# A change to a kernel

A Trainium2 kernel in Tile. Each change is traced through the code before it is run; then its result is given, and at the end why.

## The inputs

From the reference program:

~~~python
D_MODEL = 1024
BATCH = 1
SEQ = 512
DEPTH = 2
GRID_W = 64
CTX_LEN = 256
EPS = 1e-6
NEG_INF = -1e30
D_A = 512
CONV_A = 31
H_B = 8
DH_B = 64
D_B = H_B * DH_B
NA_ROWS = 8
NA_COLS = 16
H_C = 4
DK_C = 128
DV_C = 128
D_CQK = H_C * DK_C
D_CV = H_C * DV_C
SHORT_CONV = 4
SC_PAD_L = SHORT_CONV // 2
SC_PAD_R = SHORT_CONV - 1 - SC_PAD_L
CHUNK = 64
ROPE_BASE = 10000.0
N_BRANCH = 3
D_FF = 2816
FFN_CONV = 3
N_IN = 2 * D_A + 3 * D_B + 2 * D_CQK + 2 * D_CV + 4 * H_C + N_BRANCH * D_MODEL
kernel_name = "hybrid_conv_na_gdn_flow_block"
_drawn_inputs = setup_inputs
def setup_inputs(seed: int = 0) -> dict:
    key = jax.random.key(seed)
    ks = jax.random.split(key, 32)
    f32 = jnp.float32
    def nrm(k, shape, scale):
        return jax.random.normal(k, shape, f32) * scale
    def gain(k, shape):
        return 1.0 + 0.02 * jax.random.normal(k, shape, f32)
    a_init = jax.random.uniform(ks[17], (DEPTH, 2, H_C), f32, 1.0, 16.0)
    dt = jnp.exp(jax.random.uniform(ks[18], (DEPTH, 2, H_C), f32, math.log(1e-3), math.log(1e-1)))
    return {
        "x": nrm(ks[0], (BATCH, SEQ, D_MODEL), 1.0),
        "c": nrm(ks[1], (BATCH, D_MODEL), 1.0),
        "ctx": nrm(ks[2], (BATCH, CTX_LEN, D_MODEL), 1.0),
        "c_ctx": nrm(ks[3], (D_MODEL,), 1.0),
        "ada_w": nrm(ks[4], (DEPTH, D_MODEL, 6 * D_MODEL), 0.5 * D_MODEL ** -0.5),
        "ada_b": nrm(ks[5], (DEPTH, 6 * D_MODEL), 0.01),
        "norm1_g": gain(ks[6], (DEPTH, D_MODEL)),
        "norm2_g": gain(ks[7], (DEPTH, D_MODEL)),
        "w_in": nrm(ks[8], (DEPTH, D_MODEL, N_IN), D_MODEL ** -0.5),
        "conv_a_w": nrm(ks[9], (DEPTH, CONV_A, D_A), CONV_A ** -0.5),
        "conv_a_b": nrm(ks[10], (DEPTH, D_A), 0.01),
        "ln_a_g": gain(ks[11], (DEPTH, D_A)),
        "ln_a_b": nrm(ks[12], (DEPTH, D_A), 0.01),
        "qn_g": gain(ks[13], (DEPTH, DH_B)),
        "kn_g": gain(ks[14], (DEPTH, DH_B)),
        "rpb": nrm(ks[15], (DEPTH, H_B, 2 * NA_ROWS - 1, 2 * NA_COLS - 1), 0.1),
        "conv_c_w": nrm(ks[16], (DEPTH, SHORT_CONV, 2 * D_CQK + D_CV), SHORT_CONV ** -0.5),
        "a_log": jnp.log(a_init),
        "dt_bias": dt + jnp.log(-jnp.expm1(-dt)),
        "onorm_g": gain(ks[19], (DEPTH, DV_C)),
        "w_branch": nrm(ks[20], (DEPTH, N_BRANCH, D_A, D_MODEL), D_A ** -0.5),
        "w_out": nrm(ks[21], (DEPTH, D_MODEL, D_MODEL), D_MODEL ** -0.5),
        "ffn_up": nrm(ks[22], (DEPTH, D_MODEL, 2 * D_FF), D_MODEL ** -0.5),
        "ffn_conv_w": nrm(ks[23], (DEPTH, FFN_CONV, 2 * D_FF), FFN_CONV ** -0.5),
        "ffn_conv_b": nrm(ks[24], (DEPTH, 2 * D_FF), 0.01),
        "ffn_down": nrm(ks[25], (DEPTH, D_FF, D_MODEL), D_FF ** -0.5),
    }
def setup_inputs(seed=0):
    import zlib
    import numpy as np
    out = dict(_drawn_inputs(seed))
    spreads = {}
    factors = {'ctx': 2.889,
     'ada_b': 3.936,
     'norm1_g': 8.0,
     'norm2_g': 6.403,
     'conv_a_b': 64.0,
     'ln_a_g': 64.0,
     'ln_a_b': 200.0,
     'qn_g': 8.0,
     'kn_g': 8.0,
     'rpb': 30.149,
     'onorm_g': 8.0,
     'ffn_conv_b': 23.761}
    for name, (base, spread) in spreads.items():
        noise = np.random.default_rng([zlib.crc32(name.encode()), seed]).standard_normal(out[name].shape)
        drawn = base * np.exp(spread * noise) if base else spread * noise
        out[name] = jnp.asarray(drawn.astype(out[name].dtype))
    for name, factor in factors.items():
        out[name] = (out[name] * factor).astype(out[name].dtype)
    return out
~~~

## The kernel

This version passes the check below. Parts that the changes do not touch are left out, as marked.

~~~python
from collections import deque
from contextlib import ExitStack
import numpy as np
import concourse.bass as bass
import concourse.tile as tile
from concourse import mybir
F32 = mybir.dt.float32
F32R = mybir.dt.float32r
I32 = mybir.dt.int32
AF = mybir.ActivationFunctionType
ALU = mybir.AluOpType
AX = mybir.AxisListType
PSUM = bass.MemoryType.PSUM
DRAM = bass.MemoryType.DRAM
NL, NX, NT = 512, 256, 768
DEPTH = 2
EPS = 1e-6
NEG = -1e30
GW = 64
NFF = 22
FF_PARTS = ((0, 7), (7, 14), (14, 22))
WCOL = 1088
LAST_PARTS = ((("c", 0, 256),), (("l", 0, 512),))
CV_AT = ((0, 12, 24, 36), (0, 10, 20, 30))
TAPS_END = (8, 8)
# ... lines 26 to 34 stand in the diff
for _n, _c in _PAR:
    P_OFF[_n] = (P_N, P_N + _c)
    P_N += _c
def _rsqrt(nc, sm, x, n, name):
    V = nc.vector
    w = 128 if n > 24 else 24
    bf = 1 if w == 128 else 2
    t = sm.tile([128, w], F32, tag=f"rs{w}t", name=name + "t", bufs=bf)[:, :n]
    y = sm.tile([128, w], F32, tag=f"rs{w}{name}", name=name + "y", bufs=bf)[:, :n]
    V.tensor_scalar(t.bitcast(I32), x.bitcast(I32), 1, None, ALU.arith_shift_right)
    V.tensor_scalar(y.bitcast(I32), t.bitcast(I32), -1, 0x5F3759DF, ALU.mult, ALU.add)
    for _ in range(3):
        V.tensor_mul(t, y, y)
        V.scalar_tensor_tensor(t, t, -0.5, x, ALU.mult, ALU.mult)
        V.scalar_tensor_tensor(y, t, 1.5, y, ALU.add, ALU.mult)
    return y
class Net:
    def __init__(self, tc, A, out, dbg=None):
        self.tc, self.nc, self.A, self.out, self.dbg = tc, tc.nc, A, out, dbg
        self.queue, self.live, self.primed = deque(), None, None
# ... lines 55 to 57 left out
    def run(self):
        tc, nc, A = self.tc, self.nc, self.A
        with ExitStack() as es:
            pool = lambda n, b, **k: es.enter_context(tc.tile_pool(name=n, bufs=b, **k))
            self.cst = pool("cst", 1)
            self.act = pool("act", 1)
            self.wp = pool("wp", 3)
            self.sm = pool("sm", 2)
            self.tp = pool("tp", 2)
            self.pm = pool("pm", 4, space=PSUM)
            self.pb = pool("pb", 4, space=PSUM)
            self.dr = pool("dr", 1, space=DRAM)
            self.ada_setup()
            kc = self.cst.tile([128, K_N], F32, name="kc")
            nc.sync.dma_start(kc, A["kc"])
            self.kc = kc
            self.ident = kc[:, K_ID:K_ID + 128]
            self.nrm = self.cst.tile([128, 96], F32, name="nrm")
            self.par = self.cst.tile([128, DEPTH, P_N], F32, name="par")
            self.xsrc = {"l": A["xT"], "c": A["cxT"]}
            self.open_zx()
            self.x = {"l": [], "c": []}
            parts = (("l", 0, NL), ("c", 0, NX))
            def load_x(s, n):
                for k in range(8):
                    t = self.zx.tile([128, n], F32, tag=f"z{s}{k}", name=f"x{s}{k}")
                    nc.sync.dma_start(t, self.xsrc[s][k])
# ... lines 85 to 91 stand in the diff
                load_x("c", NX)
                ada[1]()
                st[parts[1]] = self.norm_stat(self.x, parts[1])
                self.h = self.new_h()
                for i in range(2):
                    if i:
                        ada[2]()
                        ada[3]()
# ... lines 100 to 102 left out
                for i in range(2):
                    ada[4 + 2 * i]()
                    ada[5 + 2 * i]()
                    for p in parts:
                        self.norm_shift(0, self.x, self.h, p, 0, 4 * i, 4 * i + 4)
                nc.sync.dma_start(self.par[:, 1], A["par"][1])
            for l in range(DEPTH):
                self.layer(l)
    def open_zx(self):
        self.zes = ExitStack()
        self.zx = self.zes.enter_context(self.tc.tile_pool(name="zx", bufs=1, side="right"))
    def p(self, l, name):
        a, b = P_OFF[name]
        return self.par[:, l, a:b]
    def bank(self, name="b"):
        return self.pb.tile([128, 512], F32, tag="b", name=name)
    def acc(self, name="m"):
        return self.pm.tile([128, 512], F32, tag="m", name=name)
    def raw(self, src, n):
        r = self.wp.tile([128, WCOL], F32, tag="raw", name="raw", bufs=2)
        self.nc.sync.dma_start(r[:, :n], src)
        return r
    def wunit(self, src, n):
        r = self.raw(src, n)
        hi = self.wp.tile([128, WCOL], F32R, tag="whi", name="whi")
        lo = self.wp.tile([128, WCOL], F32R, tag="wlo", name="wlo")
        self.nc.scalar.copy(hi[:, :n], r[:, :n])
# ... lines 130 to 144 left out
    def pair_tiles(self, s, k):
        n = NL if s == "l" else NX
        hi = self.act.tile([128, n], F32R, tag=f"h{s}{k}", name=f"h{s}{k}")
        lo = self.act.tile([128, n], F32R, tag=f"o{s}{k}", name=f"o{s}{k}")
        return hi, lo
# ... lines 150 to 196 stand in the diff
            g[:, k0:k1, :], self.mc[l][:, 8 * which + k0:8 * which + k1, :], 1.0,
            self.p(l, gname)[:, k0:k1].unsqueeze(2).to_broadcast([128, k1 - k0, 2]), ALU.add, ALU.mult)
        return g
    def new_h(self, streams=(("l", NL), ("c", NX))):
        return {s: [self.pair_tiles(s, k) for k in range(8)] for s, _ in streams}
    def norm_stat(self, x, part):
        nc, kc = self.nc, self.kc
# ... lines 204 to 206 left out
        ps = self.bank("nps")
        for k in range(8):
            sq = self.tp.tile([128, 512], F32, tag="t1", name="sq")
            nc.scalar.activation(sq[:, :n], x[s][k][:, a:e], AF.Square)
            g = 32 * (k % 4)
            nc.tensor.matmul(ps[g:g + 32, :n], kc[:, K_S1024:K_S1024 + 32], sq[:, :n], start=k < 4, stop=k >= 4)
        pe = self.tp.tile([128, 512], F32, tag="t0", name="npe")
        nc.scalar.copy(pe[:, :n], ps[:, :n])
        p2 = self.bank("nps2")
        for g in range(4):
            nc.tensor.matmul(p2[32 * g:32 * g + 32, :q], kc[:, K_S32:K_S32 + 32], pe[:, q * g:q * g + q],
                             start=True, stop=True)
        ms = self.sm.tile([128, 128], F32, tag="ms", name="ms", bufs=1)
        nc.vector.tensor_scalar(ms[:, :q], p2[:, :q], EPS, None, ALU.add)
        r = _rsqrt(nc, self.sm, ms[:, :q], q, "nr")
        rb = self.bank("nrb")
        for g in range(4):
            nc.tensor.matmul(rb[:, q * g:q * g + q], self.ident[:, 32 * g:32 * g + 1].to_broadcast([128, 128]), r,
# ... lines 225 to 232 left out
    def norm_shift(self, l, t, h, part, shift, k0, k1):
# ... lines 234 to 236 left out
        for k in range(k0, k1):
            hi, lo = h[s][k]
            sh = self.mc[l][:, 8 * shift + k, r_:r_ + 1]
            nc.scalar.activation(hi[:, a:e], t[s][k][:, a:e], AF.Identity, bias=sh)
            nc.vector.scalar_tensor_tensor(lo[:, a:e], t[s][k][:, a:e], sh, hi.bitcast(F32)[:, a:e], ALU.add, ALU.subtract)
    def norm_apply(self, l, x, h, part, rb, gain, shift):
        s = part[0]
        for k in range(8):
            t = {s: {k: self.tp.tile([128, 512], F32, tag="t1", name="nt")[:, :x[s][k].shape[1]]}}
            self.norm_scale(t, x, part, rb, gain, k, k + 1)
            self.norm_shift(l, t, h, part, shift, k, k + 1)
    def layer(self, l):
        nc, tc = self.nc, self.tc
        last = l == DEPTH - 1
        self.l, self.last = l, last
        dr = lambda n, sh: self.dr.tile(sh, F32, tag=n, name=n)
        self.d_ya, self.d_yc = dr("ya", [4, 128, NT]), dr("yc", [4, 128, NT])
        self.d_na = [dr(f"na{i}", [NT, 512]) for i in range(3)]
        self.d_sg, self.d_mg = dr("sg", [NT, 512]), dr("mg", [24, 128, NT])
        self.d_row = dr("row", [48, 128])
        self.d_ca, self.d_cy = dr("ca", [4, 128, NT]), dr("cy", [4, 128, NT])
        self.d_tok = {n: dr("tok" + n, [4, 128, 6, 128]) for n in "kv"}
        self.d_e = [dr(f"e{i}", [4, 24, 1024]) for i in range(3)]
        self.zes.close()
# ... lines 261 to 272 stand in the diff
                for i, p in enumerate(CV_AT[l]):
# ... lines 274 to 280 stand in the diff
                self.live = None
                with tc.tile_pool(name=f"gdn{l}", bufs=1) as self.gp:
                    self.marks = []
                    for pr in range(2):
                        self.gdn_core(pr)
            while self.na_left:
                self.fill(0.1)
            taps = [f for c in range(4) for f in self.conv_a_taps(c)]
# ... lines 289 to 295 stand in the diff
            yc, yb = self.merge_prep(2, 0), self.merge_prep(1, 1)
            self.merge(2, yc, True)
# ... lines 298 to 319 stand in the diff
            if self.live is None:
                self.live = q.popleft()
                if self.live is not self.primed:
                    next(self.live)
                self.primed = q[0] if q else None
                if q:
                    next(q[0])
            try:
                us -= next(self.live)
            except StopIteration:
                self.live = None
    def mm_gen(self, outs, w, xs):
        n, t = len(xs[0]), sum(o.free_size() for o in outs) * 3 / 2400
        for k in range(n):
# ... lines 334 to 337 left out
            yield t
    def proj_gen(self, src, both):
        hi, lo = self.wunit(src, 1024)
        yield 0.0
        ss = (("l", NL), ("c", NX)) if both else (("l", NL),)
        ps = {s: self.acc("pj" + s) for s, _ in ss}
        yield from self.mm_gen([ps[s][:, :n] for s, n in ss],
                               lambda k: (hi[:, 128 * k:128 * k + 128], lo[:, 128 * k:128 * k + 128]),
                               [self.h[s] for s, _ in ss])
        return {s: ps[s][:, :n] for s, n in ss}
    def parts(self):
        return (("l", 0, 256), ("l", 256, NL)) if self.last else (("l", 0, NL), ("c", 0, NX))
    def streams(self):
        return (("l", NL),) if self.last else (("l", NL), ("c", NX))
    def sl(self, s):
        return slice(NX, NT) if s == "l" else slice(0, NX)
    def proj_b(self, src, both):
        hi, lo = self.wunit(src, 1024)
        ss = (("l", NL), ("c", NX)) if both else (("l", NL),)
        ps = {s: self.acc("pj" + s) for s, _ in ss}
        self.mm_b([ps[s][:, :n] for s, n in ss],
                  lambda k: (hi[:, 128 * k:128 * k + 128], lo[:, 128 * k:128 * k + 128]), [self.h[s] for s, _ in ss])
        return {s: ps[s][:, :n] for s, n in ss}
    def conv_a_proj(self, c):
        nc, l = self.nc, self.l
        ga = yield from self.proj_gen(self.A["w_b"][l, 4 + c], not self.last)
        aa = yield from self.proj_gen(self.A["w_b"][l, c], not self.last)
        for s, n in self.streams():
            th = self.tp.tile([128, 512], F32, tag="t1", name="th")
            nc.scalar.activation(th[:, :n], ga[s], AF.Tanh, scale=0.5)
            nc.vector.scalar_tensor_tensor(th[:, :n], th[:, :n], 1.0, aa[s], ALU.add, ALU.mult)
            nc.sync.dma_start(self.d_cy[c][:, self.sl(s)], th[:, :n])
# ... lines 370 to 400 left out
    def conv_a_norm(self, t):
        nc, l, tp = self.nc, self.l, self.tp
# ... lines 403 to 418 left out
        x = tp.tile([128, 512], F32, tag="t1", name="xn")
# ... lines 420 to 426 left out
        th = tp.tile([128, 512], F32, tag="t1", name="lth")
        for c in range(4):
            nc.scalar.activation(v[:, 128 * c:128 * c + 128], b[:, 128 * c:128 * c + 128], AF.Identity,
                                 scale=self.p(l, "lag")[:, c:c + 1], bias=self.p(l, "lab")[:, c:c + 1])
        nc.scalar.activation(th, v, AF.Tanh, scale=0.5)
# ... lines 432 to 439 left out
    def na_units(self):
        w = {}
        def unit(i, t):
# ... lines 443 to 453 left out
            ev = self.tp.tile([128, 256], F32, tag="ev", name="ev", bufs=3)
            self.nc.scalar.copy(ev, ps[:, :256])
            if kind < 2:
                sq = self.tp.tile([128, 512], F32, tag="t1", name="nsq")
# ... lines 458 to 465 left out
    def na_finish(self):
# ... lines 467 to 470 left out
        self.nc.vector.tensor_scalar(n, n, 1.0 / 64, EPS, ALU.mult, ALU.add)
        r = _rsqrt(self.nc, self.sm, n, 96 - lo, "nr")
        self.nc.vector.tensor_copy(n, r)
    def og_proj(self):
        nc, l = self.nc, self.l
        self.db = self.hp.tile([128, 6, 16], F32, name="db")
        for i in range(2):
            wd = 272 if i == 0 else 256
            w = self.units_a("w_g0" if i == 0 else "w_g1", 0, wd)
            for t in ((2, 3, 0, 1, 4, 5) if self.last else (2, 3, 4, 5, 0, 1)):
                ps = self.acc("og")
                if self.last and t < 2:
# ... lines 483 to 489 left out
                ev = self.tp.tile([128, 256], F32, tag="ev", name="ev", bufs=3)
                nc.scalar.activation(ev, ps[:, :256], AF.Tanh, scale=0.5)
                nc.vector.scalar_tensor_tensor(ev, ev, 1.0, ps[:, :256], ALU.add, ALU.mult)
                nc.vector.tensor_mul(ev.rearrange("p (a b) -> p a b", b=128), ev.rearrange("p (a b) -> p a b", b=128),
                                     self.p(l, "ong").unsqueeze(1).to_broadcast([128, 2, 128]))
                nc.sync.dma_start(self.d_sg[128 * t:128 * t + 128, 256 * i:256 * i + 256], ev)
    def gates(self):
        nc, l, V, S = self.nc, self.l, self.nc.vector, self.nc.scalar
        sm, hp, db, kc = self.sm, self.hp, self.db, self.kc
        t = lambda n: sm.tile([128, 8, 6], F32, tag=n, name=n, bufs=1)
        keep = lambda n: hp.tile([128, 8, 6], F32, name=n)
        col = lambda n: self.p(l, n).unsqueeze(2).to_broadcast([128, 8, 6])
        f = lambda a: a.rearrange("p a b -> p (a b)")
        x, e, u, ln, um, mk, g = (t("gt" + c) for c in "xeulmkg")
        V.tensor_tensor(x, db[:, :, 0:8].rearrange("p t e -> p e t"), col("dtb"), ALU.add)
        V.scalar_tensor_tensor(e, x, -1.0, x, ALU.mult, ALU.min)
        S.activation(e, e, AF.Exp)
        V.tensor_scalar(u, e, 1.0, None, ALU.add)
        S.activation(ln, u, AF.Ln)
        V.tensor_scalar(um, u, -1.0, None, ALU.add)
        V.tensor_scalar(mk, um, 0.0, None, ALU.is_equal)
        V.tensor_tensor(um, um, mk, ALU.add)
        V.reciprocal(um, um)
        V.tensor_tensor(ln, ln, um, ALU.mult)
        V.tensor_tensor(ln, ln, mk, ALU.add)
        V.tensor_tensor(ln, ln, e, ALU.mult)
        V.scalar_tensor_tensor(ln, x, 0.0, ln, ALU.max, ALU.add)
        na = sm.tile([128, 8], F32, tag="gna", name="gna")
        S.activation(na, self.p(l, "alog"), AF.Exp)
        V.scalar_tensor_tensor(g, ln, -1.0, na.unsqueeze(2).to_broadcast([128, 8, 6]), ALU.mult, ALU.mult)
        self.beta, self.bd, self.G, self.eG, self.neG, self.eGt = (keep(n) for n in ("beta", "bd", "G", "eG", "neG", "eGt"))
# ... lines 521 to 529 stand in the diff
        S.activation(self.eG, self.G, AF.Exp)
        S.activation(u, u, AF.Exp)
        V.tensor_scalar(self.neG, self.eG, -1.0, None, ALU.mult)
        V.tensor_copy(self.bd, u)
        b2 = self.bank("gr")
        nc.tensor.transpose(b2[0:48, 0:128], f(self.G), self.ident)
        row = sm.tile([48, 128], F32, tag="grow", name="grow", bufs=1)
        S.copy(row, b2[0:48, 0:128])
        nc.scalar.dma_start(self.d_row, row)
    def gdn_proj(self):
        nc, l, V, S = self.nc, self.l, self.nc.vector, self.nc.scalar
        ep, hp, kc = self.ep, self.hp, self.kc
        self.qT, self.kT = [None] * 4, [None] * 4
        w = self.p(l, "ccw")
        rope = ep.tile([128, 1024], F32, tag="rope", name="rope", bufs=1)
        nc.sync.dma_start(rope, self.A["rope"])
        def first(h, i, nm, both):
            m = 4 * i + h
            ss = (("l", NL), ("c", NX)) if both else (("l", NL),)
            ps = self.proj_b(self.A["w_b"][l, 8 + m], both)
# ... lines 550 to 552 left out
            for s, n in ss:
# ... lines 554 to 556 left out
                S.activation(a[:, :n], p, AF.Copy, scale=wc(2))
                V.scalar_tensor_tensor(a[:, 2:n], p[:, 0:n - 2], wc(0), a[:, 2:n], ALU.mult, ALU.add)
                V.scalar_tensor_tensor(a[:, 1:n], p[:, 0:n - 1], wc(1), a[:, 1:n], ALU.mult, ALU.add)
                V.scalar_tensor_tensor(a[:, 0:n - 1], p[:, 1:n], wc(3), a[:, 0:n - 1], ALU.mult, ALU.add)
                S.activation(u[:, :n], a[:, :n], AF.Tanh, scale=0.5)
                V.scalar_tensor_tensor(u[:, :n], u[:, :n], 1.0, a[:, :n], ALU.add, ALU.mult)
                us.append(u)
            return tk, us, ss
        def second(tk, us, ss, nm, h, both):
            for (s, n), u in zip(ss, us):
                b = self.bank("ct")
                nt = n // 128
                for t in range(nt):
                    nc.tensor.transpose(b[:, 128 * t:128 * t + 128], u[:, 128 * t:128 * t + 128], self.ident)
                t0 = 2 if s == "l" else 0
                S.activation(tk[:, t0:t0 + nt, :], b[:, :n].rearrange("p (t c) -> p t c", c=128), AF.Copy, scale=0.5)
# ... lines 573 to 577 left out
            rc = rope[:, 0:512].rearrange("p (t c) -> p t c", c=128)
            rs = rope[:, 512:1024].rearrange("p (g f c) -> p g f c", f=2, c=32)
# ... lines 580 to 585 left out
            ss_ = self.sm.tile([128, 6], F32, tag="l2", name="l2")
            sq = ep.tile([128, 128], F32, tag="l2q", name="l2q")
            for t in range(t0, 6):
                S.activation(sq, tk[:, t, :], AF.Square, accum_out=ss_[:, t:t + 1])
            V.tensor_scalar(ss_[:, t0:], ss_[:, t0:], EPS, None, ALU.add)
            r = _rsqrt(nc, self.sm, ss_[:, t0:], 6 - t0, f"l2r{t0}")
            if nm == "q":
                V.tensor_scalar(r, r, 128.0 ** -0.5, None, ALU.mult)
            for t in range(t0, 6):
                S.activation(tk[:, t, :], tk[:, t, :], AF.Copy, scale=r[:, t - t0:t - t0 + 1])
            if nm == "k":
                nc.scalar.dma_start(self.d_tok["k"][h], tk)
        def third(tk, ss, nm, h):
            if nm == "v":
                return
            xT = hp.tile([128, NT], F32, tag=f"{nm}T{h}", name=f"{nm}T{h}")
            for s, n in ss:
                b = self.bank("xT")
                f0 = 2 if s == "l" else 0
                for t in range(n // 128):
                    nc.tensor.transpose(b[:, 128 * t:128 * t + 128], tk[:, f0 + t, :], self.ident)
                S.copy(xT[:, self.sl(s)], b[:, :n])
            (self.qT if nm == "q" else self.kT)[h] = xT
        pend = []
        for step in range(15):
            if step < 12:
                h, i = step // 3, (0, 1, 2)[step % 3]
                nm = "qkv"[i]
                both = not (self.last and nm == "q")
                pend.append((first(h, i, nm, both), nm, h, both))
            if 1 <= step <= 12:
                (tk, us, ss), nm, h, both = pend[step - 1]
                second(tk, us, ss, nm, h, both)
            if step >= 3:
                (tk, us, ss), nm, h, both = pend[step - 3]
                third(tk, ss, nm, h)
    def gdn_core(self, pr):
        nc, l, V, S, Gp, T = self.nc, self.l, self.nc.vector, self.nc.scalar, self.nc.gpsimd, self.nc.tensor
# ... lines 624 to 630 stand in the diff
            h = 2 * pr + hh
            Ds = []
            for d in range(2):
                D = gp.tile([128, 1024], F32, tag="D", name="D", bufs=3)[:, 0:768].rearrange("p (t c) -> p t c", c=128)
                r0 = 24 * d + 6 * h
                nc.sync.dma_start(D.rearrange("p t c -> p (t c)"),
                                  self.d_row[r0:r0 + 6].rearrange("a b -> (a b)").unsqueeze(0).to_broadcast([128, 768]))
                for t in range(6):
                    V.scalar_tensor_tensor(D[:, t, :], D[:, t, :], self.G[:, 4 * d + h, t:t + 1], mk[d],
                                           ALU.subtract, ALU.min)
                S.activation(D, D, AF.Exp)
                Ds.append(D)
            for t0, t1 in ((2, 6), (0, 2)):
                kk = self.bank("kk")
                for t in range(t0, t1):
# ... lines 646 to 648 left out
                for d in range(2):
                    for t in range(t0, t1):
                        V.scalar_tensor_tensor(E[:, 12 * d + 6 * hh + t, :], kk[:, 128 * (t - t0):128 * (t - t0) + 128],
                                               self.beta[:, 4 * d + h, t:t + 1], Ds[d][:, t, :], ALU.mult, ALU.mult)
                self.fill(FILL[self.l]["e"])
                if t0 < c0:
                    continue
                qk = self.bank("qk")
                for t in range(t0, t1):
# ... lines 658 to 660 left out
                for d in range(2):
                    u = 12 * d + 6 * hh
                    V.tensor_tensor(Am[:, u + t0:u + t1, :],
                                    qk[:, :128 * (t1 - t0)].rearrange("p (t c) -> p t c", c=128),
                                    Ds[d][:, t0:t1, :], ALU.mult)
# ... lines 666 to 676 left out
        order = ((0, 1, 2, 3, 4, 5), (1, 0, 5, 4, 3, 2))
        Sst, seen = {}, set()
        for step in range(6):
            us = [(hh, d, order[d][step]) for hh in range(2) for d in range(2)]
# ... lines 681 to 732 left out
        for hh in range(2):
# ... lines 734 to 747 left out
            for s, n in self.streams():
# ... lines 749 to 752 left out
                ev = gp.tile([128, 768], F32, tag="Y", name="oev")
                S.copy(ev[:, :n], b[:, :n])
                nc.scalar.dma_start(self.d_yc[h][:, self.sl(s)], ev[:, :n])
    def gdn_inverse(self, E):
        nc, V, S, T, gp = self.nc, self.nc.vector, self.nc.scalar, self.nc.tensor, self.gp
# ... lines 758 to 795 left out
        Y = gp.tile([128, 12, 64], F32, tag="Y", name="Y")
# ... lines 797 to 847 left out
    def mg_units(self):
        nc, l = self.nc, self.l
        def unit(m):
            ps = yield from self.proj_gen(self.A["w_b"][l, 20 + m], not self.last)
            for s, n in self.streams():
                ev = self.tp.tile([128, 512], F32, tag="t1", name="mge")
# ... lines 854 to 856 left out
    def attention(self, taps):
        nc, l, V, S, Gp, T = self.nc, self.l, self.nc.vector, self.nc.scalar, self.nc.gpsimd, self.nc.tensor
        ap, sm = self.ap, self.sm
# ... lines 860 to 943 left out
        def values(s, hp, g, pts):
# ... lines 945 to 954 left out
            if g == (3 if s == "l" else 1):
                ev = self.tp.tile([128, 512], F32, tag="t0", name="yev")
# ... lines 957 to 976 left out
        nc, S, V = self.nc, self.nc.scalar, self.nc.vector
# ... lines 978 to 989 left out
    def merge(self, br, y, first=False):
        nc, l, V, S = self.nc, self.l, self.nc.vector, self.nc.scalar
        for q in range(4):
            hi, lo = self.wunit(self.A["w_br"][l, br, q], 1024)
            for j in range(2):
# ... lines 995 to 999 left out
                th = self.ap.tile([128, NT], F32, tag="mth", name="mth", bufs=4)
# ... lines 1001 to 1010 left out
        nc, l, V, S = self.nc, self.l, self.nc.vector, self.nc.scalar
# ... lines 1012 to 1041 left out
    def ffn(self):
        nc, l, V, S = self.nc, self.l, self.nc.vector, self.nc.scalar
        fw, fb = self.p(l, "ffw"), self.p(l, "ffb")
        ss = self.streams()
        with self.tc.tile_pool(name=f"ffn{l}", bufs=2) as fp:
            def conv(m, ps, which):
                res = {}
                for s, n in ss:
# ... lines 1050 to 1052 left out
                    V.scalar_tensor_tensor(a[:, 1:n], p[:, 0:n - 1], fw[:, 3 * m:3 * m + 1], a[:, 1:n], ALU.mult, ALU.add)
                    V.scalar_tensor_tensor(a[:, 0:n - 1], p[:, 1:n], fw[:, 3 * m + 2:3 * m + 3], a[:, 0:n - 1],
                                           ALU.mult, ALU.add)
                    res[s] = a
                return res
            def up(i):
                res, ws, pss = [], [], []
                groups = [[p] for p in self.parts()] if i == 0 else [[(s, 0, n) for s, n in ss]]
                for m, pool, tag in ((i, self.pm, "m"), (NFF + i, self.pb, "b")):
                    ws.append(self.wunit(self.A["f_up"][l, m], 1024))
                    pss.append({s: pool.tile([128, 512], F32, tag=tag, name="up" + s) for s, _ in ss})
                    if i:
                        self.up_mm(ws[-1], pss[-1], groups[0])
                        res.append(conv(m, pss[-1], "gv"[len(res)]))
                        self.one()
# ... lines 1068 to 1073 left out
            def down(k0, k1, hid, parts, after=None):
                for m in range(8):
                    hi, lo = self.wunit(self.A["f_dn"][l, m, :, k0:k1, :], 128 * (k1 - k0))
                    ps = [self.acc("dn")[:, :e - a] for _, a, e in parts]
                    self.mm_b(ps, lambda k: (hi[:, 128 * k:128 * k + 128], lo[:, 128 * k:128 * k + 128]),
                              [[(u[:, a:e], v[:, a:e]) for u, v in hid[s]] for s, a, e in parts])
                    for p, (s, a, e) in zip(ps, parts):
                        r_ = 0 if s == "l" else 1
                        x = self.x[s][m][:, a:e]
                        V.scalar_tensor_tensor(x, p, self.mc[l][:, 40 + m, r_:r_ + 1], x, ALU.mult, ALU.add)
                        if after:
                            nc.sync.dma_start(after[s][m][:, a:e], x)
                    if not after:
                        self.one()
            for k0, k1 in FF_PARTS:
                hid = {s: [] for s, _ in ss}
                for i in range(k0, k1):
                    g, v = up(i)
                    for s, n in ss:
# ... lines 1093 to 1096 left out
                        S.copy(hi, v[s])
                        V.tensor_sub(lo, v[s], hi)
                        hid[s].append((hi, lo))
                whole = [(s, 0, n) for s, n in ss]
                if k1 < NFF:
                    down(k0, k1, hid, whole)
                elif self.last:
# ... lines 1104 to 1110 stand in the diff
                    for parts in LAST_PARTS:
                        down(k0, k1, hid, parts, self.xsrc)
                        for p in parts:
                            rb = self.norm_stat(self.x, p)
                            self.one(1)
                            self.norm_apply(l + 1, self.x, self.h, p, rb, g1, 0)
                    self.one(100)
    def up_mm(self, w, ps, parts):
        hi, lo = w
# ... lines 1120 to 1137 stand in the diff
    ac = (t % GW).astype(np.float32)[:, None] * inv
    cr, sr, cc, sc = np.cos(ar), np.sin(ar), np.cos(ac), np.sin(ac)
# ... lines 1140 to 1157 stand in the diff
    par = {"n1": colm(a["norm1_g"]), "n2": colm(a["norm2_g"]), "cab": colm(a["conv_a_b"]), "lag": colm(a["ln_a_g"]),
           "lab": colm(a["ln_a_b"]), "qn": np.tile(a["qn_g"], (1, 2))[:, :, None], "kn": np.tile(a["kn_g"], (1, 2))[:, :, None],
           "alog": rep(a["a_log"]), "dtb": rep(a["dt_bias"]), "ong": rep(a["onorm_g"]), "caw": tapm(a["conv_a_w"]),
           "ccw": tapm(a["conv_c_w"]), "ffw": tapm(a["ffn_conv_w"]), "ffb": colm(a["ffn_conv_b"]), "adab": colm(a["ada_b"])}
    o["par"] = c(np.concatenate([par[n] for n, _ in _PAR], 2))
    w = a["w_in"]
    tiles = lambda v, m: c(v.reshape(L, -1, 128, m, 128).transpose(0, 3, 2, 1, 4)).reshape(L, m, 128, -1)
    wide = lambda v: c(v.reshape(L, 2, 4, 128, v.shape[2]).transpose(0, 1, 3, 2, 4)).reshape(L, 2, 128, 4 * v.shape[2])
    o["w_b"] = tiles(np.concatenate([w[:, :, 0:1024], w[:, :, 2560:4096], w[:, :, 4624:7696]], 2), 44)
    na = [w[:, :, 1024 + 512 * k + 256 * hf:1024 + 512 * k + 256 * hf + 256] for hf in range(2) for k in range(3)]
    o["w_a"] = c(np.concatenate([wide(v) for v in na], 1))
    o["w_g0"] = wide(np.concatenate([w[:, :, 4096:4352], w[:, :, 4608:4624]], 2))
    o["w_g1"] = wide(w[:, :, 4352:4608])
    br = a["w_branch"].reshape(L, 3, 4, 128, 4, 2, 128).transpose(0, 1, 4, 3, 5, 2, 6)
    o["w_br"] = c(br).reshape(L, 3, 4, 128, 1024)
    o["w_o"] = tiles(a["w_out"], 8)
    o["f_up"] = tiles(a["ffn_up"], 44)
    o["f_dn"] = tiles(a["ffn_down"], 8).reshape(L, 8, 128, NFF, 128)
    q, kk = np.arange(128), np.arange(256)
    qr, qc = q // 16, q % 16
    ka, kr, kc_ = kk // 128, (kk % 128) // 16, kk % 16
    idx = np.zeros((3, 128, 256), np.int64)
    for ty, (g, w0) in enumerate(((0, 0), (1, 8), (3, 32))):
        qcol = 16 * g + qc
        kcol = w0 + 16 * ka + kc_
        cs = np.clip(qcol - 8, 0, GW - 16)
        ok = (kcol[None] >= cs[:, None]) & (kcol[None] < cs[:, None] + 16)
        dr = kr[None] - qr[:, None] + 7
        dc = np.clip(kcol[None] - qcol[:, None] + 15, 0, 30)
        idx[ty] = np.where(ok, dr * 31 + dc, 15 * 31)
    rpb = np.concatenate([a["rpb"].reshape(L, 8, 15 * 31), np.full((L, 8, 1), NEG, f)], 2)
# ... lines 1189 to 1191 left out
def build(nc, arrays, dbg=None):
    A = {n: nc.dram_tensor(n, v.shape, mybir.dt.from_np(v.dtype), kind="ExternalInput").ap() for n, v in arrays.items()}
# ... lines 1194 to 1197 left out
    with tile.TileContext(nc) as tc:
        Net(tc, A, out, d).run()
def kernel(**inputs):
    import concourse.bacc as _bacc
    from concourse.bass_utils import run_bass_kernel_spmd as _run
    arrays = _layout({k: np.asarray(v) for k, v in inputs.items()})
# ... lines 1204 to 1206 left out
    got = np.asarray(r.results[0]["out_0_dram"])
    return np.ascontiguousarray(got.reshape(1024, NL).T).reshape(1, NL, 1024)
~~~

## The check

Each version is built for the chip and then run in the instruction-level simulator with its race detector on. The run must end, and the outputs must be finite and agree with the reference within bounds. A version can fail by a data race, a semaphore race, a deadlock, NaN or inf, wrong values, a read of memory that it has not written, or a refusal by the build. The simulator fills memory that was never written with NaN and refuses most reads of bytes that still belong to an earlier tile. Tile gives a tile its slot at its first write; tiles of one tag take their slots in the order in which the code first writes them, while other ready work may be reordered; a deadlock over slots is found when the kernel is built. The race detector takes semaphore waits and drains, with what follows from them, as order. Queue order serves between TensorE's matmuls and transposes, except in the row-tile case below; on another engine it does not order a compute instruction's write after an earlier compute instruction's read, whatever the distance. It also counts as data races, when nothing orders them, two engines on one PSUM bank and 32-partition quadrant, reads included; two matmuls from different row tiles of one tiling mode into one bank and quadrant; and two Pool instructions in which different Q7 cores both read or both write the same 16 partitions, the cores being counted from each operand's start partition. A wait on an engine's compute instruction covers its earlier compute instructions. Most reads of SBUF or PSUM bytes last written under another tensor's name are refused, padding included.

## Change 1, to the kernel above

~~~diff
--- before.py
+++ after.py
@@ -26,9 +26,8 @@
 TAP_SPLIT = ((0, 0, 20), (0, 0, 30))
 FILL = (dict(e=3.5, sub=38.0, y32=1.0, t32=2.5, y64=1.0, t64=1.0, a=0.4, b=0.6, c=0.4, d=0.6, out=1.5, x=2.0, pre=2.5, att=2.5),
         dict(e=3.5, sub=38.0, y32=1.0, t32=2.5, y64=1.0, t64=1.0, a=0.4, b=0.6, c=0.4, d=0.6, out=1.5, x=2.0, pre=2.5, att=2.5))
-K_ID, K_TF, K_TB, K_MF, K_MB = (128 * i for i in range(5))
-K_S1024, K_S32, K_SEL = 640, 672, 704
-K_N = 706
+K_ID, K_S1024, K_S32, K_N = 0, 128, 160, 192
+K_TF, K_TB, K_MF, K_MB = (128 * i for i in range(4))
 _PAR = [("n1", 8), ("n2", 8), ("cab", 4), ("lag", 4), ("lab", 4), ("qn", 1), ("kn", 1), ("alog", 8), ("dtb", 8),
         ("ong", 128), ("caw", 124), ("ccw", 48), ("ffw", 132), ("ffb", 44), ("adab", 48)]
 P_OFF, P_N = {}, 0
@@ -85,7 +84,7 @@
                     self.x[s].append(t)
             with tc.tile_pool(name="start", bufs=1) as sp:
                 load_x("l", NL)
-                ada = self.ada_steps(0, (2, 3, 0, 1), sp)
+                ada = self.ada_first((2, 3, 0, 1), sp)
                 st = {parts[0]: self.norm_stat(self.x, parts[0])}
                 ada[0]()
                 nc.sync.dma_start(self.par[:, 0], A["par"][0])
@@ -150,47 +149,81 @@
     def ada_setup(self):
         nc = self.nc
         c = self.sm.tile([128, 16], F32, name="c")
-        th = self.sm.tile([128, 16], F32, name="th0")
+        self.sl2 = self.sm.tile([128, 16], F32, name="th0")
         nc.sync.dma_start(c, self.A["c2"])
-        nc.scalar.activation(th, c, AF.Tanh, scale=0.5)
-        nc.vector.scalar_tensor_tensor(th, th, 1.0, c, ALU.add, ALU.mult)
-        self.csl = self.cst.tile([128, 8, 32], F32, name="csl")
-        nc.vector.memset(self.csl, 0.0)
-        nc.vector.tensor_scalar(self.csl[:, :, 0:2], th.rearrange("p (k r) -> p k r", r=2), 0.5, None, ALU.mult)
+        nc.scalar.activation(self.sl2, c, AF.Tanh, scale=0.5)
+        nc.vector.scalar_tensor_tensor(self.sl2, self.sl2, 1.0, c, ALU.add, ALU.mult)
+        nc.vector.tensor_scalar(self.sl2, self.sl2, 0.5, None, ALU.mult)
         self.mc = [self.cst.tile([128, 48, 2], F32, name=f"mc{l}") for l in range(DEPTH)]
-    def ada_steps(self, l, chunks, pool=None):
+        nc.vector.memset(self.mc[DEPTH - 1], 0.0)
+    def ada_rows(self):
+        nc = self.nc
+        b = self.bank("cT")
+        nc.tensor.transpose(b[0:16, 0:128], self.sl2, self.ident)
+        row = self.tp.tile([128, 256], F32, tag="ev", name="crow", bufs=3)[0:16, 0:128]
+        nc.scalar.copy(row, b[0:16, 0:128])
+        d = self.dr.tile([16, 128], F32, tag="crow", name="d_crow")
+        nc.sync.dma_start(d, row)
+        t = self.dp.tile([128, 2048], F32, name="crows", bufs=1)
+        nc.sync.dma_start(t, d.rearrange("a b -> (a b)").unsqueeze(0).to_broadcast([128, 2048]))
+        self.crows = t.rearrange("p (k r c) -> p r k c", r=2, c=128)
+    def ada_first(self, chunks, pool):
         nc = self.nc
         halves = [(n, h) for n in chunks for h in range(2)]
         ring, st = [], {}
+        csl = pool.tile([128, 8, 32], F32, name="csl")
+        nc.vector.memset(csl, 0.0)
+        nc.vector.tensor_copy(csl[:, :, 0:2], self.sl2.rearrange("p (k r) -> p k r", r=2))
         def load(i):
             if i < len(halves):
                 n, h = halves[i]
-                r = (pool or self.wp).tile([128, 4, 512], F32, tag="ar", name="ar", bufs=8 if pool else 1)
-                nc.sync.dma_start(r, self.A["ada_w"][l, 512 * h:512 * h + 512, 512 * n:512 * n + 512]
+                r = pool.tile([128, 4, 512], F32, tag="ar", name="ar", bufs=6)
+                nc.sync.dma_start(r, self.A["ada_w"][512 * h:512 * h + 512, 512 * n:512 * n + 512]
                                   .rearrange("(k p) c -> p k c", p=128))
                 ring.append(r)
         def step(i):
             n, h = halves[i]
             if i == 0:
-                for j in range(2 if pool else 1):
-                    load(j)
+                load(0)
+                load(1)
             if h == 0:
                 st["ps"] = self.bank("ada")
             ps, r = st["ps"], ring[i]
             for k in range(4):
-                nc.tensor.matmul(ps[32 * k:32 * k + 32, :], self.csl[:, 4 * h + k, :], r[:, k, :], start=h == 0, stop=h == 1)
-            load(i + (2 if pool else 1))
+                nc.tensor.matmul(ps[32 * k:32 * k + 32, :], csl[:, 4 * h + k, :], r[:, k, :], start=h == 0, stop=h == 1)
+            load(i + 2)
             if h == 0:
                 return
             ev = self.tp.tile([128, 512], F32, tag="t0", name="adae")
             nc.scalar.copy(ev, ps)
             for j in range(4):
                 nc.tensor.transpose(ps[:, 128 * j:128 * j + 128], ev[:, 128 * j:128 * j + 128], self.ident)
-            m = self.mc[l][:, 4 * n:4 * n + 4, :]
+            m = self.mc[0][:, 4 * n:4 * n + 4, :]
             nc.vector.tensor_reduce(m, ps.rearrange("p (a k r) -> p a r k", a=4, k=4)[:, :, 0:2, :], AX.X, ALU.add)
-            nc.vector.tensor_tensor(m, m, self.p(l, "adab")[:, 4 * n:4 * n + 4].unsqueeze(2).to_broadcast([128, 4, 2]),
+            nc.vector.tensor_tensor(m, m, self.p(0, "adab")[:, 4 * n:4 * n + 4].unsqueeze(2).to_broadcast([128, 4, 2]),
                                     ALU.add)
         return [lambda i=i: step(i) for i in range(len(halves))]
+    def ada_steps(self, l, tiles):
+        V = self.nc.vector
+        ring = []
+        def load(i):
+            if i < 2 * len(tiles):
+                r = self.dp.tile([128, 512], F32, tag="at", name="at", bufs=2)
+                self.nc.sync.dma_start(r, self.A["ada_t"][l, tiles[i // 2], :, 512 * (i % 2):512 * (i % 2) + 512])
+                ring.append(r)
+        def step(i):
+            t, w = tiles[i], ring
+            if i == 0:
+                load(0)
+            for h in range(2):
+                load(2 * i + h + 1)
+                w = ring[2 * i + h].rearrange("p (k c) -> p k c", c=128)
+                for r in range(1 if l == DEPTH - 1 and t >= 16 else 2):
+                    p = self.tp.tile([128, 512], F32, tag="t1", name="aj").rearrange("p (k c) -> p k c", c=128)
+                    m = self.mc[l][:, t, r:r + 1]
+                    V.tensor_tensor_reduce(p, w, self.crows[:, r, 4 * h:4 * h + 4], 1.0,
+                                           m if h else self.p(l, "adab")[:, t:t + 1], ALU.mult, ALU.add, accum_out=m)
+        return [lambda i=i: step(i) for i in range(len(tiles))]
     def ada_gain(self, l, which, gname, k0=0, k1=8):
         g = self.sm.tile([128, 8, 2], F32, tag="gain", name="gain")
         self.nc.vector.scalar_tensor_tensor(
@@ -261,12 +294,13 @@
         with tc.tile_pool(name=f"cv{l}", bufs=1) as self.cp:
             with tc.tile_pool(name=f"head{l}", bufs=1) as self.hp:
                 with tc.tile_pool(name=f"pre{l}", bufs=2) as self.ep:
+                    self.km = self.hp.tile([128, 512], F32, name="km")
+                    nc.sync.dma_start(self.km, self.A["km"])
                     self.og_proj()
                     self.gates()
                     self.gdn_proj()
                 na, mg = self.na_units(), self.mg_units()
                 cv = [self.conv_a_proj(i) for i in range(4)]
-                ada = [self.step(f) for f in self.ada_steps(0, range(4, 10))] if l == 0 else []
                 ln = [self.conv_a_norm(t) for t in range(2 if last else 0, 6)]
                 n3 = len(na) // 3
                 order = list(na)
@@ -274,7 +308,7 @@
                     order.insert(i + p, cv[i])
                 order.append(self.na_finish())
                 for i, f in enumerate(mg):
-                    order += [f] + ada[i:i + 1]
+                    order.append(f)
                     if len(mg) - i <= len(ln):
                         order.append(ln[len(ln) - len(mg) + i])
                 self.queue = deque(order)
@@ -289,7 +323,21 @@
             self.open_zx()
             with tc.tile_pool(name=f"att{l}", bufs=2) as self.ap:
                 self.attention(taps)
-                self.fill(1e9)
+        with ExitStack() as es:
+            if not last:
+                self.dp = es.enter_context(tc.tile_pool(name="ada", bufs=2))
+                self.ada_rows()
+                self.todo = self.ada_steps(0, range(16, 48)) + self.ada_steps(1, range(48))
+            else:
+                self.todo = []
+            self.finish(l)
+        if last:
+            self.zes.close()
+    def finish(self, l):
+        nc, tc, last = self.nc, self.tc, self.last
+        while self.queue or self.live:
+            self.fill(6.0)
+            self.one(2)
         with tc.tile_pool(name=f"mrg{l}", bufs=2) as self.ap:
             self.z = {s: [self.zx.tile([128, n], F32, tag=f"z{s}{k}", name=f"z{s}{k}") for k in range(8)]
                       for s, n in self.streams()}
@@ -298,22 +346,16 @@
             ya = self.merge_prep(0, 0)
             self.merge(1, yb)
             self.merge(0, ya)
-            if l == 0:
-                self.todo = self.ada_steps(0, (10, 11)) + self.ada_steps(1, range(8))
-                self.spare = self.ada_steps(1, (8, 9)), self.ada_steps(1, (10, 11))
-            else:
-                self.todo = self.spare[1]
+            self.one(len(self.todo) - 56)
             self.out_proj()
         self.ffn()
-        if last:
-            self.zes.close()
     def one(self, n=1):
-        for _ in range(min(n, len(self.todo))):
+        for _ in range(max(0, min(n, len(self.todo)))):
             self.todo.pop(0)()
     def step(self, f):
         yield 0.0
         f()
-        yield 1.0
+        yield 0.0
     def fill(self, us):
         q = self.queue
         while us > 0 and (q or self.live):
@@ -521,9 +563,9 @@
         S.activation(x, db[:, :, 8:16].rearrange("p t e -> p e t"), AF.Tanh, scale=0.5)
         V.tensor_scalar(self.beta, x, 0.5, 0.5, ALU.mult, ALU.add)
         b = self.bank("gc")
-        nc.tensor.matmul(b[:, 0:24], kc[:, K_TF:K_TF + 128], f(g)[:, 0:24], start=True, stop=True)
-        nc.tensor.matmul(b[:, 24:48], kc[:, K_TB:K_TB + 128], f(g)[:, 24:48], start=True, stop=True)
-        nc.tensor.matmul(b[:, 48:96], kc[:, K_TF + 127:K_TF + 128].to_broadcast([128, 128]), f(g), start=True, stop=True)
+        nc.tensor.matmul(b[:, 0:24], self.km[:, K_TF:K_TF + 128], f(g)[:, 0:24], start=True, stop=True)
+        nc.tensor.matmul(b[:, 24:48], self.km[:, K_TB:K_TB + 128], f(g)[:, 24:48], start=True, stop=True)
+        nc.tensor.matmul(b[:, 48:96], self.km[:, K_TF + 127:K_TF + 128].to_broadcast([128, 128]), f(g), start=True, stop=True)
         V.tensor_copy(f(self.G), b[:, 0:48])
         V.tensor_tensor(f(u), b[:, 48:96], f(self.G), ALU.subtract)
         S.activation(f(self.eGt), b[:, 48:96], AF.Exp)
@@ -624,7 +666,7 @@
         gp, kc = self.gp, self.kc
         E = gp.tile([128, 24, 128], F32, tag="E", name="E")
         Am = gp.tile([128, 24, 128], F32, tag="A", name="A")
-        mk = (kc[:, K_MF:K_MF + 128], kc[:, K_MB:K_MB + 128])
+        mk = (self.km[:, K_MF:K_MF + 128], self.km[:, K_MB:K_MB + 128])
         c0 = 2 if self.last else 0
         dst = Am
         for hh in range(2):
@@ -1104,7 +1146,6 @@
                     down(k0, k1, hid, whole, {"l": self.out})
                 else:
                     self.one(100)
-                    self.todo = self.spare[0]
                     g1 = self.ada_gain(l + 1, 1, "n1")
                     self.xsrc = {q: self.dr.tile([8, 128, w], F32, tag="x" + q, name="x" + q) for q, w in ss}
                     self.h = self.new_h()
@@ -1120,18 +1161,15 @@
         self.mm_b([ps[s][:, a:e] for s, a, e in parts], lambda k: (hi[:, 128 * k:128 * k + 128], lo[:, 128 * k:128 * k + 128]),
                   [[(u[:, a:e], v[:, a:e]) for u, v in self.h[s]] for s, a, e in parts])
 def _consts():
-    k = np.zeros((128, K_N), np.float32)
+    k, m = np.zeros((128, K_N), np.float32), np.zeros((128, 512), np.float32)
     i = np.arange(128)
     k[:, K_ID:K_ID + 128] = np.eye(128)
-    k[:, K_TF:K_TF + 128] = i[:, None] <= i[None]
-    k[:, K_TB:K_TB + 128] = i[:, None] >= i[None]
-    k[:, K_MF:K_MF + 128] = np.where(i[None] >= i[:, None], 0.0, NEG)
-    k[:, K_MB:K_MB + 128] = np.where(i[None] <= i[:, None], 0.0, NEG)
+    m[:, K_TF:K_TF + 128] = i[:, None] <= i[None]
+    m[:, K_TB:K_TB + 128] = i[:, None] >= i[None]
+    m[:, K_MF:K_MF + 128] = np.where(i[None] >= i[:, None], 0.0, NEG)
+    m[:, K_MB:K_MB + 128] = np.where(i[None] <= i[:, None], 0.0, NEG)
     k[:, K_S1024:K_S1024 + 32] = 1.0 / 1024
     k[:, K_S32:K_S32 + 32] = 1.0 / 32
-    for g in range(4):
-        for r in range(2):
-            k[32 * g + r, K_SEL + r] = 1.0
     t = np.arange(NL)
     inv = np.power(np.float32(10000.0), -np.arange(32, dtype=np.float32) / np.float32(32)).astype(np.float32)
     ar = (t // GW).astype(np.float32)[:, None] * inv
@@ -1140,18 +1178,19 @@
     C = np.concatenate([cr, cr, cc, cc], 1).reshape(4, 128, 128).transpose(1, 0, 2)
     S = np.concatenate([-sr, sr, -sc, sc], 1).reshape(4, 128, 128).transpose(1, 0, 2)
     rope = np.concatenate([C.reshape(128, 512), S.reshape(128, 512)], 1).astype(np.float32)
-    return k, rope
+    return k, m, rope
 def _layout(a):
     f = np.float32
     c = np.ascontiguousarray
     L = DEPTH
     o = {}
-    o["kc"], o["rope"] = _consts()
+    o["kc"], o["km"], o["rope"] = _consts()
     o["eye32"] = c(np.broadcast_to(np.eye(32, dtype=f).reshape(1, 1024), (128, 1024)))
     o["xT"] = c(a["x"][0].T).reshape(8, 128, NL)
     o["cxT"] = c(a["ctx"][0].T).reshape(8, 128, NX)
     o["c2"] = c(np.stack([a["c"][0].reshape(8, 128), a["c_ctx"].reshape(8, 128)], -1).transpose(1, 0, 2)).reshape(128, 16)
-    o["ada_w"] = c(a["ada_w"])
+    o["ada_w"] = c(a["ada_w"][0, :, :2048])
+    o["ada_t"] = c(a["ada_w"].transpose(0, 2, 1)).reshape(L, 48, 128, 1024)
     colm = lambda v: v.reshape(L, -1, 128).transpose(0, 2, 1)
     rep = lambda v: np.broadcast_to(v.reshape(L, 1, -1), (L, 128, v.reshape(L, -1).shape[1]))
     tapm = lambda v: v.reshape(L, v.shape[1], -1, 128).transpose(0, 3, 2, 1).reshape(L, 128, -1)
~~~

### Trace

1. Hunks in order.
 - Constants: `kc` shrinks from 706 to 192 columns; the masks get their own offsets 0 to 511; `K_SEL` goes.
 - Start: `ada_first` replaces `ada_steps(0, ...)`.
 - Ada block: `self.sl2` (pool `sm`), `mc[1]` memset, new `ada_rows` (one `pb` bank, one `ev` slot, DRAM tag `crow`, SBUF `crows`), `ada_first` (ring `ar` 8 to 6, local `csl`), new `ada_steps` on VectorE (tags `at`, `t1`).
 - Layer: `km` in `hp`; ada units leave the queue.
 - Tail: the queue drains in `finish`, after pools `cv` and `att` close; pool `ada` is open during merge and FFN of layer 0.
 - `one`, `step`, the `todo` accounting; removal of `spare`.
 - `gates` and `gdn_core` read `self.km`.
 - `_consts` and `_layout`: `km`, a sliced `ada_w`, a transposed `ada_t`.

2. Constants. `kc` holds identity at 0, 1/1024 at 128 to 159, 1/32 at 160 to 191, total 192. `norm_stat` reads `K_S1024:K_S1024 + 32` and `K_S32:K_S32 + 32`, inside. `km` is [128, 512], and K_MB ends at 512. `self.km` is written by `nc.sync.dma_start(self.km, self.A["km"])` before `self.gates()`, and belongs to `hp`. The `gdn` pool is nested inside `head`, so `mk` in `gdn_core` reads a live tile. Closed for the printed readers.

3. `ada_first`. `sl2` is 0.5·c·(1+tanh(c/2)), as the old `csl` columns held. `csl` is memset, then columns 0:2 of each k are copied, so every stationary byte is written. Chunks are 2, 3, 0, 1, eight halves. The largest column is 512·3+512 = 2048, the slice width of `ada_w[0, :, :2048]`. Ring: step 0 loads 0 and 1 and, after its matmuls, 2; step 4 loads half 6, which needs the slot of half 0, read in step 0. Step 7 loads nothing. Six slots suffice. The indices used, `ada[0]` to `ada[7]`, match. Chunks 0 to 3 fill tiles 0 to 15 of `mc[0]`, what norm 1 needs.

4. `ada_rows`. `sl2` was written in `ada_setup`; its tag has one tile, so nothing rotated over it. The transpose of [128, 16] goes to `b[0:16, 0:128]`, fp32; ScalarE copies these 16 rows, and the DMA writes all of `d`. The broadcast reads `d` flat, 2048 elements. Row j of `d` is column j = 2k + r of `sl2`, because `c2` is [128, 8, 2]. So `"p (k r c) -> p r k c"` gives crows[r, k, c] = silu input 128k + c of stream r. Right.

5. `ada_t`. `transpose(0, 2, 1)` gives [L, 6144, 1024], then (L, 48, 128, 1024): partition p of tile t is output 128t + p, free index the input. Half h covers inputs 512h to 512h+511, that is k = 4h to 4h+3, matched with `self.crows[:, r, 4 * h:4 * h + 4]`. All three streams are [128, 4, 128] fp32 in SBUF starting at partition 0, so the different-quadrant hazard the Trainium skill gives for VectorE inputs does not arise. `p(l, "adab")[:, t:t + 1]` starts the sum for h = 0 and `m` continues it for h = 1. At h = 0, does anything read `m` unwritten? No: only h = 1 reads it, after the first `accum_out=m`. The same [128, 1] cell as scalar and accumulator within one instruction: the pointer scalar is the initial value, and the accumulator is written by the trailing accumulator read that the Trainium skill's VectorE page describes. The argument order of `tensor_tensor_reduce` is not shown; a residual risk.

6. Ring of `ada_steps`. Step 0, h = 0: load 0, load 1, read 0. h = 1: load 2 takes the slot of 0, already read; read 1. Middle, i = 10: load 21 then read 20; load 22 then read 21. Last of the first list, i = 31: load 63, read 62; load 64 is refused by `i < 2 * len(tiles)`. The second list's load 0 then takes the slot of 62. Two slots never have to hold three live tiles.

7. Is every modulation value issued before its reader? `todo` has 32 + 48 = 80 entries. The drain pops two per turn; then `self.one(len(self.todo) - 56)` brings the total popped to at least 24, tiles 16 to 39 of layer 0, before `out_proj`. That covers gate 16 to 23 and the second norm 24 to 39. Tiles 40 to 47 are read in `down`. In the first FFN part, `up(i)` for i = 1 to 6 calls `self.one()` twice each, 12 pops against 8. Then `self.one(100)` empties the at most 56 left before `ada_gain(l + 1, 1, "n1")`, with `dp` still open. In layer 1 `todo` is empty; `one(-56)` is clamped by `max(0, ...)`.

8. Layer 1 skips r = 1 for t >= 16. Does `ada_gain` read both columns there? It does, [.., 2], and the `memset` of `mc[1]` wrote those. Layer 1 streams are only "l", so zeros do not reach an output. Tiles 0 to 15 get both streams.

9. Queue drained after `att` and `cv` close. Left in the queue can be `mg_units` and `conv_a_norm`. The printed lines of both take tiles from `tp`, `wp`, `pm` and DRAM, and `self.h` lives in `act`; lines 403 to 418 and 432 to 439 are left out, so a tile from `cp` there cannot be excluded by print, though `tp` is the only pool the function aliases. `merge_prep` comes after the drain, so its DRAM inputs are written first in code order.

10. Queue pace. Twelve ada halves, 1.0 µs of budget each, left layer 0's queue. Could `conv_a_norm` now be reached before the taps write `d_ca`? The first norm follows mg unit 18 in layer 0, each 8·768·3/2400 = 7.68 µs, so 19 units are about 146 µs. In layer 1, which never had ada units, it follows unit 20 at 5.12 µs each, about 107 µs, with the same `FILL` entries. Layer 0 keeps more mg work ahead than the unaltered layer 1 does. The count of fills in attention is left out, so this is strong support rather than proof.

11. Tag `t1`, two slots: an ada product `p` is written and never read, so it frees at once. Can a generator suspended in `fill(6.0)` hold `t1`? `conv_a_proj` and `mg_units` create theirs after `proj_gen` ends. `conv_a_norm` creates `xn` and `lth`; should it yield while holding one, slots come from the free pool, and the product uses the other. `pb` is touched only in `ada_rows`, its bank freed by one ScalarE copy. No cycle appears.

12. Pools. `ada` is entered through `es` and leaves before `zes.close()` in layer 1; `zx` is on the right side, so nesting of the left holds. `mrg` and `ffn` open and close inside. Space in layer 0's tail: added 8192 + 2·2048 = 12288 bytes; removed `ar` of `wp` 8192, `csl` 1024, `kc` 2080 with its slot padded to 32 bytes, total 11296. Net growth is 992 bytes; the full total cannot be formed because FFN lines are left out. `km` adds 2048 in `head` against 11296 freed there.

13. Weighing. No printed line gives a fault. The riskiest access is the chained accumulation into `mc`, which closes through `m if h else self.p(l, "adab")[:, t:t + 1]` and the pop counts of step 7. Remaining risks, in order: a refusal over the new instruction or 1 KiB more space in layer 0's FFN, then the queue pace towards `d_ca`. The forecast is a pass.

Verdict before the run: it passes the check (chance of passing: 75 in 100).

### Result

The version passed the check.

## Why change 1 passed

A near version read memory that it had not written, or went out of bounds:

~~~text
RuntimeError: Attempt to read data for sbuf tensor mc0_84 (id: 8) accessed memory that's partially uninitialized
~~~

From that version to this one:

~~~diff
--- before.py
+++ after.py
@@ -156,4 +156,5 @@
         nc.vector.tensor_scalar(self.sl2, self.sl2, 0.5, None, ALU.mult)
         self.mc = [self.cst.tile([128, 48, 2], F32, name=f"mc{l}") for l in range(DEPTH)]
+        nc.vector.memset(self.mc[DEPTH - 1], 0.0)
     def ada_rows(self):
         nc = self.nc
@@ -346,8 +347,9 @@
             self.merge(1, yb)
             self.merge(0, ya)
+            self.one(len(self.todo) - 56)
             self.out_proj()
         self.ffn()
     def one(self, n=1):
-        for _ in range(min(n, len(self.todo))):
+        for _ in range(max(0, min(n, len(self.todo)))):
             self.todo.pop(0)()
     def step(self, f):
~~~

The change breaks most easily where modulation values are made on demand. In layer 0, `self.todo` holds 32 entries for tiles 16 to 47 of `mc[0]`, then 48 for `mc[1]`. The drain in `finish` pops two per turn while the queue lasts, so its count depends on how much of the queue is left.

`self.one(len(self.todo) - 56)` sets a floor. After p pops, with p below 24, it pops 24 - p more, so tiles 16 to 39 are issued before `self.out_proj()`. Tiles 40 to 47 follow by the end of the `up` calls of the first FFN part, where `up(1)` to `up(6)` make 12 calls of `self.one()`; `down` reads `40 + m` only afterwards.

The near version lacks that line, and its run stopped on an unwritten part of `mc0_84`, the tile named `mc0`. It also lacks the `memset` of `mc[DEPTH - 1]`, but that writes the tile named `mc1`, not the one in the message. In the printed lines its pops before `out_proj` depended on the drain alone, so a reader was issued ahead of the step writing its tile. The reader is likely in `out_proj` or the second norm; the message names no instruction, and those lines are left out.

The deciding rule comes from the message and the check: the simulator refuses most reads of unwritten bytes. Tile derives its waits from code order and cannot order a read after a write that the code places later.

The `max(0, ...)` in `one` changes nothing, since `range` of a negative number is already empty.

The trace in hindsight. The forecast was right. Step 7 decided it: 80 entries, at least 24 popped before `out_proj`, 12 pops against the 8 tiles 40 to 47. It recounts correctly and names the deciding line that the near version lacks.

One statement is false. Step 11: "`pb` is touched only in `ada_rows`"; `ada_first` also takes a `pb` bank with `self.bank("ada")`. Its conclusion of no cycle stands.

Steps 9, 10 and 12 rested partly on left-out lines: tiles `conv_a_norm` may take from `cp`, the fills in attention, and the FFN's space. Step 7's assignment of tiles 16 to 39 to readers also rests on unseen lines of `out_proj`. The pass settles these, and step 5's doubt about `tensor_tensor_reduce` arguments, for the simulator only; a chip was not run.

To carry over. When precomputed values become work popped from a list between other stages, count the pops guaranteed before each reader in code order, leaving out pops whose number depends on how long a queue takes to drain.
